# A change to a kernel

A Trainium2 kernel in raw Bass. Each change is traced through the code before it is run; then its result is given, and at the end why.

## The inputs

From the reference program:

~~~python
D_MODEL = 1024
BATCH = 1
SEQ = 1024
DEPTH = 1
N_MIXERS = 2
EPS = 1e-6
GDN_QK_HEADS = 8
GDN_V_HEADS = 16
GDN_HEAD_DIM = 128
GDN_CONV = 4
GDN_CHUNK = 64
GDN_QK_W = GDN_QK_HEADS * GDN_HEAD_DIM
GDN_V_W = GDN_V_HEADS * GDN_HEAD_DIM
GDN_CONV_W = 2 * GDN_QK_W + GDN_V_W
GDN_IN = GDN_CONV_W + GDN_V_W + 2 * GDN_V_HEADS
NSA_HEADS = 16
NSA_GROUPS = 4
NSA_HPG = NSA_HEADS // NSA_GROUPS
NSA_HEAD_DIM = 64
NSA_CMP_LEN = 32
NSA_CMP_STRIDE = 16
NSA_SLC_LEN = 64
NSA_TOP_K = 8
NSA_WINDOW = 512
NSA_QBLOCK = 128
NSA_Q_W = NSA_HEADS * NSA_HEAD_DIM
NSA_KV_W = NSA_GROUPS * NSA_HEAD_DIM
NSA_IN = 2 * NSA_Q_W + 6 * NSA_KV_W + 3 * NSA_HEADS
REL_BUCKETS = 32
REL_MAX_DIST = 128
NEG_INF = -1e30
N_HEADS_A = 4
HEAD_DIM_A = 64
W_A = N_HEADS_A * 2 * HEAD_DIM_A
N_HEADS_B = 4
HEAD_DIM_B = D_MODEL // 8
W_B = N_HEADS_B * HEAD_DIM_B
CONV_W = 4
Q_BLOCK = 128
MLSTM_CHUNK = 64
N_IN = 4 * W_A + 5 * W_B + 2 * N_HEADS_B + 2 * D_MODEL
_drawn_inputs = setup_inputs
def setup_inputs(seed=0):
    out = dict(first_inputs(seed))
    for name, value in second_inputs(seed + 1).items():
        if name != "x":
            out[name + "_2"] = value
    return out
def setup_inputs(seed=0):
    import zlib
    import numpy as np
    out = dict(_drawn_inputs(seed))
    spreads = {}
    factors = {'ada_b': 3.06}
    for name, (base, spread) in spreads.items():
        noise = np.random.default_rng([zlib.crc32(name.encode()), seed]).standard_normal(out[name].shape)
        drawn = base * np.exp(spread * noise) if base else spread * noise
        out[name] = jnp.asarray(drawn.astype(out[name].dtype))
    for name, factor in factors.items():
        out[name] = (out[name] * factor).astype(out[name].dtype)
    return out
~~~

## The kernel

This version passes the check below. Parts that the changes do not touch are left out, as marked.

~~~python
from contextlib import ExitStack
import numpy as np
import concourse.bass as bass
from concourse import mybir
F32 = mybir.dt.float32
F32R = mybir.dt.float32r
ALU = mybir.AluOpType
ACT = mybir.ActivationFunctionType
AX = mybir.AxisListType.X
P = 128
D = 1024
T = 1024
KD = D // P
NT = T // P
HALF = 512
EPS = 1e-6
QK_HEADS = 8
V_HEADS = 16
# ... lines 19 to 33 left out
def stage_norm(nc, ctx, io, keep):
    own = ExitStack()
    with own:
        def sb(name, shape, dt=F32):
            return own.enter_context(nc.sbuf_tensor(name, shape, dt))
        def ps(name):
            return own.enter_context(nc.psum_tensor(name, [P, HALF], F32))
        sem = nc.alloc_semaphore
# ... lines 42 to 57 left out
        h_hi, h_lo = keep["h_hi"], keep["h_lo"]
# ... lines 59 to 62 left out
        const_in = keep["const_in"]
        eps_set = keep["eps_set"]
# ... lines 65 to 80 left out
        def sync(sp, first_weights, next_weights, constants):
            sp.dma_start(cond[:], io["c"].broadcast_to([P, D])).then_inc(cond_in, 16)
            for dst, src in ((keep["ones"], io["ones"]), (keep["ident"], io["ident"])):
                sp.dma_start(dst[:], src).then_inc(const_in, 16)
            for k in range(KD):
                sp.dma_start(x_sb[:, k, :], io["xT"][:, k, :]).then_inc(x_in[k], 16)
            for dst, src in ((ada_b, io["ada_b"]), (g_col, io["norm_g"])):
                sp.dma_start(dst[:], src).then_inc(small_in, 16)
# ... lines 89 to 101 left out
        def scalar(act):
# ... lines 103 to 112 left out
            for i in range(2):
                nc.scalar.activation(rinv[:, i * HALF:(i + 1) * HALF], ps_ss[i][:], ACT.Ln,
                                     scale=1.0 / D, bias=keep["eps"][:, 0:1]).then_inc(ln_done, 1)
# ... lines 116 to 126 left out
        def tensor(pe, pieces):
            pe.wait_ge(const_in, 32)
            for j in range(KD // 2):
                pe.wait_ge(pair_done, j + 1)
                for i in range(2):
                    last = nc.tensor.matmul(ps_ss[i][:], keep["ones"][:], sq[:, 2 * j % 4, i * HALF:(i + 1) * HALF],
# ... lines 133 to 141 left out
        def vector(dve, split):
# ... lines 143 to 158 left out
            nc.vector.memset(keep["eps"][:], EPS).then_inc(eps_set, 1)
# ... lines 160 to 180 left out
        def vector_gate(dve):
# ... lines 182 to 185 left out
            nc.vector.tensor_tensor(keep["gate"][:], sums[:, 2 * KD:3 * KD], ada_b[:, 2 * KD:3 * KD], ALU.add
# ... lines 187 to 189 left out
N_CONV = [4] * QK_HEADS + [0]
Z_SHARE = (0, 2, 2, 1, 2, 1, 2, 1, 5)
CARRIED = (3, 5, 7)
JOB_AT = [1 + sum(N_CONV[:i]) + sum(Z_SHARE[:i]) for i in range(QK_HEADS + 2)]
SLOTS = NT + 2
AHEAD = 10
def plan(i):
# ... lines 197 to 204 left out
    def finish(s):
# ... lines 206 to 215 left out
        if j == 1 and N_CONV[i]:
            for m, (square, total, scale) in enumerate(((1, 5, 6), (7, 11, 14), (17, 22, 23), (24, 28, 30))):
                w = (m // 2, m % 2)
                behind.append((square, ("nsquare",) + w))
# ... lines 220 to 258 left out
    ahead = i < QK_HEADS
# ... lines 260 to 295 left out
def stage_deltanet(nc, ctx, io, keep, norm):
    own = ExitStack()
    with own:
        def sb(name, shape, dt=F32):
            return own.enter_context(nc.sbuf_tensor(name, shape, dt))
        def ps(name):
            return own.enter_context(nc.psum_tensor(name, [P, HALF], F32))
        sem = nc.alloc_semaphore
        h_hi, h_lo, ident, ones = keep["h_hi"], keep["h_lo"], keep["ident"], keep["ones"]
        w_raw, w_hi, w_lo, tri, conv_w, adt = (keep[n] for n in ("w_raw", "w_hi", "w_lo", "tri", "conv_w", "adt"))
# ... lines 306 to 314 left out
        U = sb("U", [P, NT, 2, P])
        AL = sb("AL", [P, BLK, BLK])
        UL = sb("UL", [P, BLK, BLK])
        lane_tmp = sb("lane_tmp", [P, 256])
        TD = sb("TD", [P, 2 * NT, 2 * BLK])
        PM = sb("PM", [P, 2 * NT, 2 * BLK])
        nsq = PM[:].rearrange("p u t -> p (u t)")[:, 0:HALF]
        nrm = [PM[:].rearrange("p u t -> p (u t)")[:, HALF:2 * HALF], sb("nrm", [P, HALF])[:]]
        S = sb("S", [P, 2, P])
        Dl = sb("Dl", [P, 2, P])
        vn = sb("vn", [P, 2, P])
        oT = sb("oT", [P, 2, 2, P])
        cols = sb("cols", [P, NT, 64])
        eg = sb("eg", [P, NT, V_HEADS])
        nbe = sb("nbe", [P, NT, V_HEADS])
        edl = sb("edl", [P, NT, 2])
        gl = sb("gl", [P, NT, 2])
        qbias = sb("qbias", [P, 2])
        p_job = [ps("p_job0"), ps("p_job1")]
        p_mone, p_mtwo, p_turn, p_pre = ps("p_mone"), ps("p_mtwo"), ps("p_turn"), ps("p_pre")
        p_head = [ps("p_head0"), ps("p_head1")]
        p_query = [p_mone, p_mtwo]
        grow = vb[:].rearrange("p a b c -> p (a b c)")[:, 0:T]
        gt0 = vb[:].rearrange("p a b c -> p (a b c)")[:, T:2 * T]
        gt1 = kd[:].rearrange("p a b c -> p (a b c)")[:, 0:T]
        N_IT = QK_HEADS + 1
        N_JOBS = JOB_AT[-1]
        plans = [plan(i) for i in range(N_IT)]
        cst = sem("b_cst")
        w_in = sem("b_w_in"); w_hi_done = sem("b_w_hi"); w_lo_done = sem("b_w_lo")
        half_done = sem("b_half"); evac_done = sem("b_evac"); conv_step = sem("b_conv")
        pad_set = sem("b_pad"); silu_done = sem("b_silu")
        nsq_done = sem("b_nsq"); nss_done = sem("b_nss"); nln = sem("b_nln"); nexp = sem("b_nexp"); nmul = sem("b_nmul")
        z_stored = [sem("b_zst0"), sem("b_zst1")]
        g_act = sem("b_gact"); g_dve = sem("b_gdve"); g_pe = sem("b_gpe"); g_out = sem("b_gout")
        rows_in = sem("b_rows")
        diff_done = sem("b_diff"); mask_done = sem("b_mask"); decay_done = sem("b_decay"); dbeta_done = sem("b_dbeta")
        edge_dve = sem("b_edged"); edge_act = sem("b_edgea"); gl_done = sem("b_gl"); qexp = sem("b_qexp"); qd_done = sem("b_qd")
        gram_ready = sem("b_gram"); gram_used = sem("b_gramu")
        v_ready = sem("b_vr"); vb_done = sem("b_vb"); k_ready = sem("b_kr"); kd_done = sem("b_kd")
        relayed = sem("b_relay"); al_in = sem("b_alin"); eye_in = sem("b_eyein"); lane_done = sem("b_lane")
        turned = sem("b_turned"); ul_out = sem("b_ulout"); diag_in = sem("b_diag"); u_zero = sem("b_uzero")
# ... lines 357 to 363 stand in the diff
        Uu = U[:].rearrange("p c a t -> p (c a) t")
        atu = at[:].rearrange("p c a t -> p (c a) t")
        TL = AL
        def job(i, j):
            return JOB_AT[i] + j
        def conv_dst(i, j):
            return (qv[:, 0, :], kT[:, i % 2, :], qv[:, 1, :], qv[:, 2, :])[j]
        def slot(i, c):
            return (NT * i + c) % SLOTS
        def gams(i, b):
            return gam[:, slot(i, 2 * b):slot(i, 2 * b) + 2]
        def job_bank(J, h):
            return (p_mone, p_mtwo)[h] if J == 1 else p_job[h]
        def k_bank(p):
            return p_job[1] if p else p_mone
        def z_head(i, j):
            return job(i, j) - 1 - sum(N_CONV[:i + (j >= 0)])
        def first_right(J):
            return [i for i in range(2, N_IT) if J == JOB_AT[i] - (i in CARRIED)]
        def before(J):
            i = max(i for i in range(N_IT) if JOB_AT[i] <= J)
            return i, J - JOB_AT[i]
        def blk(n):
            return slice(n * BLK, (n + 1) * BLK)
        def grid(bank, lo, hi, w, n0, n1):
            return bank[lo:hi, 0:(n1 - n0) * w].rearrange("p (u t) -> p u t", t=w)
        with nc.Block() as block:
            @block.sync
            def _(sp):
                def load(J):
                    if J >= 1:
                        sp.wait_ge(w_lo_done, J)
                    sp.dma_start(w_raw[:], io["w1"][J]).then_inc(w_in, 16)
                def constants():
                    for dst, src in ((tri[:], io["tri"]), (conv_w[:], io["conv_w"]),
                                     (adt[32:48, 0:2], io["adt"])):
                        sp.dma_start(dst, src).then_inc(cst, 16)
                norm["sync"](sp, load, lambda: load(2), constants)
                for i in range(N_IT):
                    g = i - 1
                    for s in plans[i]:
                        if s[0] == "weights" and 2 < job(i, s[1]) + 2 < N_JOBS:
                            load(job(i, s[1]) + 2)
                        elif s[0] == "bcast":
                            if i == 0:
                                sp.wait_ge(g_dve, 11)
                                sp.wait_ge(g_act, 5)
                                sp.dma_start(io["grows"][0:V_HEADS, :], grow[0:V_HEADS, :]).then_inc(g_out, 16)
                                sp.dma_start(io["grows"][V_HEADS:2 * V_HEADS, :], grow[32:48, :]).then_inc(g_out, 16)
# ... lines 413 to 418 left out
                            for kind in range(2):
                                for a in range(2):
                                    r = kind * V_HEADS + 2 * i + a
# ... lines 422 to 425 left out
                            sp.wait_ge(gram_used, 2 * (4 * p + b) + 1)
                            if p >= 1:
                                sp.wait_ge(al_in, 16 * p)
                            for n in range(NB):
                                first = n * 2 * NT + 4 * b
                                sp.dma_start(io["a_lanes"][first:first + 4].rearrange("u s t -> s u t"),
                                             atu[blk(n), 4 * b:4 * b + 4, blk(n)]).then_inc(relayed, 16)
                        elif s[0] == "lanes_in":
                            if g >= 1:
                                sp.wait_ge(ul_out, 32 * g)
                            sp.dma_start(UL[0:LANES], io["eye"]).then_inc(eye_in, 16)
                            sp.wait_ge(relayed, 16 * 4 * NB * (g + 1))
                            sp.dma_start(AL[0:LANES], io["a_lanes"]).then_inc(al_in, 16)
                        elif s[0] == "lanes_out":
                            sp.wait_ge(lane_done, N_LANE * (g + 1))
                            if g >= 1:
                                sp.wait_ge(diag_in, N_DIAG * g)
                            sp.dma_start(io["u_lanes"], UL[0:LANES]).then_inc(ul_out, 16)
                            sp.wait_ge(turned, g + 1)
                            sp.dma_start(io["t_lanes"], TL[0:LANES]).then_inc(ul_out, 16)
                        elif s[0] == "diag_in":
                            if g >= 1:
                                sp.wait_ge(solve_ready, 2 * NT * g)
                            else:
                                sp.wait_ge(u_zero, 2)
                            sp.wait_ge(ul_out, 32 * (g + 1))
                            for n in range(NB - 1):
                                cut = blk(1) if n == 1 else blk(0)
                                sp.dma_start(TD[blk(n), :, cut], io["t_lanes"][n * 2 * NT:(n + 1) * 2 * NT].rearrange(
                                    "u t s -> t u s")).then_inc(diag_in, 16)
                            for n in range(NB):
                                sp.dma_start(Uu[blk(n), :, blk(n)], io["u_lanes"][n * 2 * NT:(n + 1) * 2 * NT].rearrange(
                                    "u s t -> s u t")).then_inc(diag_in, 16)
                        elif s[0] == "zstore":
                            J = job(i, s[1])
                            sp.wait_ge(evac_done, 2 * J + 2)
                            sp.dma_start(io["z_scr"][z_head(i, s[1])], pre[:, J % 2, TAPS - 1:]
                                         ).then_inc(z_stored[z_head(i, s[1]) % 2], 16)
                        elif s[0] == "write":
                            g, c = i - 1, s[1]
                            sp.wait_ge(o_done, NT * g + c + 1)
                            sp.dma_start(io["o_scr"][2 * g:2 * g + 2, :, c * P:(c + 1) * P].rearrange("a p t -> p a t"),
# ... lines 468 to 474 stand in the diff
                nc.gpsimd.memset(U[:], 0.0).then_inc(u_zero, 1)
                nc.gpsimd.memset(TD[:], 0.0).then_inc(u_zero, 1)
                pool.wait_ge(cst, 48)
                for i in range(N_IT):
                    g = i - 1
                    for s in plans[i]:
                        if s[0] == "decay":
                            b = s[2]
                            pool.wait_ge(diff_done, 4 * i + b + 1)
                            x = gams(i, b).rearrange("p a b c -> p (a b) c")
                            nc.gpsimd.tensor_tensor(x, x, bc(tri[:], 1, 4), ALU.add).then_inc(mask_done, 1)
                        elif s[0] == "dexp":
                            b = s[2]
                            pool.wait_ge(decay_done, 4 * i + b + 1)
                            if i >= 1:
                                pool.wait_ge(merge_ready, 4 * g + 3)
                            else:
                                pool.wait_ge(rows_in, 64)
                            for a in range(2):
                                last = nc.gpsimd.tensor_tensor(
                                    at[:, 2 * b:2 * b + 2, a, :], gams(i, b)[:, :, a, :],
                                    rows[:, 0, a, 2 * b * P:(2 * b + 2) * P].rearrange("p (c t) -> p c t", c=2),
                                    ALU.mult)
                                if a == 1:
                                    last.then_inc(dbeta_done, 1)
                        elif s[0] == "queries":
                            pool.wait_ge(qexp, s[1] + 1)
                            pool.wait_ge(nmul, 4 * (s[1] + 1))
                            nc.gpsimd.tensor_tensor(qd[:], qd[:], bc(qv[:, 0, :], 1, 2), ALU.mult).then_inc(qd_done, 1)
            @block.scalar
            def _(act):
                def evac(J, h, func=ACT.Copy):
                    act.wait_ge(half_done, 2 * J + h + 1)
                    nc.scalar.activation(pre[:, J % 2, TAPS - 1 + h * HALF:TAPS - 1 + (h + 1) * HALF], job_bank(J, h)[:],
                                         func).then_inc(evac_done, 1)
                norm["scalar"](act)
                def first_tap(i, j):
                    nc.scalar.activation(conv_dst(i, j), pre[:, job(i, j) % 2, 0:T], ACT.Copy,
                                         scale=conv_w[:, i, j, 0:1]).then_inc(conv_step, 1)
                act.wait_ge(cst, 48)
                nc.scalar.preload_act_table_set(EXP_LN)
                nc.scalar.activation(adt[32:48, 0:1], adt[32:48, 0:1], ACT.Exp).then_inc(g_act, 1)
# ... lines 517 to 532 left out
                for i in range(N_IT):
                    g = i - 1
                    for s in plans[i]:
# ... lines 536 to 572 left out
                        elif s[0] == "nsquare":
                            w, h = s[1:]
                            m = 4 * i + 2 * w + h
                            src = (qv[:, 0, :] if w == 0 else kT[:, i % 2, :])[:, h * HALF:(h + 1) * HALF]
# ... lines 577 to 583 left out
                            nc.scalar.activation(nsq, src, ACT.Square).then_inc(nsq_done, 1)
                        elif s[0] == "norm":
# ... lines 586 to 592 left out
                            nc.scalar.activation(nrm[m % 2], p_pre[:], ACT.Ln, bias=keep["eps"][:, 0:1]).then_inc(nln, 1)
# ... lines 594 to 617 left out
                        elif s[0] == "merge":
                            q = s[1]
                            act.wait_ge(merge_ready, 4 * g + q + 1)
                            if q == 0:
                                act.wait_ge(nmul, 4 * min(i + 1, QK_HEADS))
# ... lines 623 to 642 left out
                        elif s[0] == "write":
# ... lines 644 to 646 left out
                            if m >= 2:
                                act.wait_ge(o_stored[c % 2], 16 * (m // 2))
# ... lines 649 to 799 left out
            def _(dve):
# ... lines 801 to 818 left out
                def tap(i, j, q):
                    dst = conv_dst(i, j)
                    dve.wait_ge(conv_step, 16 * i + 4 * j + q)
                    nc.vector.scalar_tensor_tensor(dst, pre[:, job(i, j) % 2, q:q + T], conv_w[:, i, j, q:q + 1], dst,
                                                   ALU.mult, ALU.add).then_inc(conv_step, 1)
                dve.wait_ge(cst, 48)
# ... lines 825 to 841 left out
                for i in range(N_IT):
                    g = i - 1
                    for s in plans[i]:
# ... lines 845 to 853 left out
                        elif s[0] == "norm":
                            w, h = s[1:]
                            m = 4 * i + 2 * w + h
                            src = (qv[:, 0, :] if w == 0 else kT[:, i % 2, :])[:, h * HALF:(h + 1) * HALF]
                            dve.wait_ge(nexp, m + 1)
                            nc.vector.tensor_tensor(src, src, nrm[m % 2], ALU.mult).then_inc(nmul, 1)
# ... lines 860 to 937 left out
                        elif s[0] == "merge":
                            q = s[1]
                            dve.wait_ge(merge_ready, 4 * g + q + 1)
                            if q == 0:
                                dve.wait_ge(nmul, 4 * min(i + 1, QK_HEADS))
# ... lines 943 to 983 left out
def stage_out(nc, io, keep, own):
    if True:
        def sb(name, shape, dt=F32):
            return own.enter_context(nc.sbuf_tensor(name, shape, dt))
        sem = nc.alloc_semaphore
        h_hi, h_lo, ones, eps, ident = (keep[n] for n in ("h_hi", "h_lo", "ones", "eps", "ident"))
        y2_hi = sb("y2_hi", [P, V_HEADS - KD - 2, T], F32R)
        y2_lo = sb("y2_lo", [P, V_HEADS - KD - 2, T], F32R)
        next_hi, next_lo = keep["m_hi"], keep["m_lo"]
        x1 = sb("x1", [P, KD, T])
        W3 = 3 * P
        w_raw = keep["m_raw"][:].rearrange("p (q c) -> p q c", q=2)
        w_hi = sb("wo_hi", [P, 2, W3], F32R)
        w_lo = sb("wo_lo", [P, 2, W3], F32R)
        ob = sb("ob", [P, 3, T])
        zb = sb("zb", [P, 3, T])
        sq = sb("sq3", [P, 2, T])
        sq_hi, sq_lo = (part[:, V_HEADS - KD - 4:V_HEADS - KD - 2, :] for part in (y2_hi, y2_lo))
        ones_r = sb("ones_r", [P, P], F32R)
        rinv = sb("rinv3", [P, T])
        nw = sb("nw", [P, 1])
        fg = sb("fg", [P, KD])
        np_col = sb("np_col", [P, KD])
        fn = sb("fn", [P, KD])
        both = sb("both", [P, KD])
        p_out = [own.enter_context(nc.psum_tensor(f"p_out{i}", [P, HALF], F32)) for i in range(6)]
        p_ss = [own.enter_context(nc.psum_tensor(f"p_ss{i}", [P, HALF], F32)) for i in range(2)]
        p_s2 = p_out[4:6]
        rin2 = ob[:, 0, :]
        eps2 = sb("eps2", [P, 1])
        total = ob[:, 1:3, :]
        hn = [zb[:, q, :] for q in range(3)]
        def y(part, n):
            low, middle, high = ((h_hi, next_hi, y2_hi), (h_lo, next_lo, y2_lo))[part]
            if n < KD:
                return low[:, n, :]
            return middle[:, n - KD, :] if n < KD + 2 else high[:, n - KD - 2, :]
        cst = sem("c_cst"); x_in = sem("c_x"); o_in = [sem(f"c_o{q}") for q in range(3)]; z_in = [sem(f"c_z{q}") for q in range(3)]
        sq_done = sem("c_sq"); sqhi_done = sem("c_sqhi"); sqlo_done = sem("c_sqlo"); ones_set = sem("c_ones"); ss_done = sem("c_ss"); ln_done = sem("c_ln"); rinv_done = sem("c_rinv")
        gz_done = sem("c_gz"); y_done = sem("c_y"); yhi_done = sem("c_yhi"); ylo_done = sem("c_ylo")
        w_in = [sem("c_w0"), sem("c_w1")]; whi_done = sem("c_whi"); wlo_done = sem("c_wlo"); w_used = sem("c_wu")
        bank_used = sem("c_bank")
        sq2 = sem("c_sq2"); ss2 = sem("c_ss2"); ln2 = sem("c_ln2"); ri2 = sem("c_ri2")
        hh = sem("c_hh"); hhi = sem("c_hhi"); hlo = sem("c_hlo"); fn_set = sem("c_fn"); both_set = sem("c_both"); added = sem("c_add"); rt_ready = sem("c_rt"); rc_done = sem("c_rc"); x1_out = sem("c_x1o")
# ... lines 1028 to 1035 stand in the diff
                sp.dma_start(ob[:, m % 3, :], io["o_scr"][m]).then_inc(o_in[m % 3], 16)
            def load_w(m):
                q, n = steps[m]
                c0, cn = first_ch[q] * P, CH_PASS[q] * P
                if m >= 2:
                    sp.wait_ge(wlo_done, m - 1)
# ... lines 1042 to 1053 stand in the diff
                load_w(m)
            sp.wait_ge(wlo_done, len(steps))
            next_load(0)
            for k in range(KD):
                if k == first_ch[2]:
                    next_load(1)
                sp.wait_ge(bank_used, 2 * (k + 1))
                sp.dma_start(io["x1_scr"][k], x1[:, k, :]).then_inc(x1_out, 16)
            next_load(2)
            sp.wait_ge(x1_out, 16 * KD)
            sp.wait_ge(hlo, KD)
            sp.wait_ge(rc_done, 2)
        def scalar(act):
            def squares(k):
                act.wait_ge(both_set, 5)
                act.wait_ge(bank_used, 2 * (k + 1))
                for r in range(2):
                    if 2 <= k < KD - 1:
                        act.wait_ge(added, 2 * (k - 2) + r + 1)
                    elif k < 2:
                        act.wait_ge(ylo_done, V_HEADS)
                        act.wait_ge(ss_done, V_HEADS)
                    dst = total[:, r, :] if k == 0 else zb[:, r, :] if k == KD - 1 else sq[:, r, :]
                    nc.scalar.activation(dst, x1[:, k, :], ACT.Square,
                                         scale=(1.0 if r else both[:, k:k + 1])).then_inc(sq2, 1)
            nc.scalar.preload_act_table_set(EXP_LN)
            def square(n):
                act.wait_ge(o_in[n % 3], 16 * (n // 3 + 1))
                if n >= 2:
                    act.wait_ge(ss_done, n - 1)
# ... lines 1084 to 1095 stand in the diff
                    act.wait_ge(y_done, n)
                for i in range(2):
                    nc.scalar.activation(rinv[:, i * HALF:(i + 1) * HALF], p_ss[i][:], ACT.Ln,
                                         scale=1.0 / DH, bias=eps[:, 0:1]).then_inc(ln_done, 1)
                act.wait_ge(ln_done, 2 * n + 2)
                nc.scalar.activation(rinv[:], rinv[:], ACT.Exp, scale=-0.5).then_inc(rinv_done, 1)
                if n + 2 < V_HEADS:
                    square(n + 2)
                act.wait_ge(y_done, n + 1)
                nc.scalar.activation(y(0, n), zb[:, n % 3, :], ACT.Copy).then_inc(yhi_done, 1)
            for k in range(KD):
                squares(k)
            act.wait_ge(ss2, 1)
            for i in range(2):
                nc.scalar.activation(rin2[:, i * HALF:(i + 1) * HALF], p_s2[i][:], ACT.Ln, scale=1.0 / D,
                                     bias=eps2[:, 0:1]).then_inc(ln2, 1)
            act.wait_ge(ln2, 2)
            nc.scalar.activation(rin2, rin2, ACT.Exp, scale=-0.5).then_inc(ri2, 1)
            for k in range(KD):
                act.wait_ge(hh, k + 1)
                nc.scalar.activation(h_hi[:, k, :], hn[k % 3], ACT.Copy).then_inc(hhi, 1)
                if k == 1:
                    act.wait_ge(y_done, V_HEADS)
                    act.wait_ge(ss2, 2)
                    for i in range(2):
                        nc.scalar.activation(rinv[:, i * HALF:(i + 1) * HALF], p_ss[i][:], ACT.Ln, scale=1.0 / D,
                                             bias=eps[:, 0:1]).then_inc(ln2, 1)
                if k == 2:
                    act.wait_ge(ln2, 4)
                    nc.scalar.activation(rinv[:], rinv[:], ACT.Exp, scale=-0.5).then_inc(ri2, 1)
            act.wait_ge(rt_ready, 1)
            for i in range(2):
                nc.scalar.activation(keep["rin_col"][:, 4 * i:4 * i + 4], p_ss[i][:, 0::P], ACT.Copy
                                     ).then_inc(rc_done, 1)
            act.wait_ge(x1_out, 16 * KD)
            act.wait_ge(rc_done, 2)
        def tensor(pe, next_pieces):
            def sums(n):
                pe.wait_ge(sqlo_done, n + 1)
                if n >= 1:
                    pe.wait_ge(ln_done, 2 * n)
                for i in range(2):
                    cut = slice(i * HALF, (i + 1) * HALF)
# ... lines 1139 to 1144 left out
            def final_sums(r, part):
                bank = (p_s2, p_ss)[r]
                src = (total, sq, zb)[part]
                if part == 0:
                    pe.wait_ge(added, 2 * (KD - 3) - 1 + r)
                    pe.wait_ge(ln_done, 2 * V_HEADS)
# ... lines 1151 to 1153 left out
                for i in range(2):
                    last = nc.tensor.matmul(bank[i][:], ones[:], src[:, r, i * HALF:(i + 1) * HALF],
# ... lines 1156 to 1158 left out
            for m, (q, n) in enumerate(steps):
                if q == 2 and n == V_HEADS - 1:
# ... lines 1161 to 1164 left out
                for c in range(CH_PASS[q]):
                    if q == 0 and c == 2 and n + 2 < V_HEADS:
                        sums(n + 2)
                    hi, lo = w_hi[:, m % 2, c * P:(c + 1) * P], w_lo[:, m % 2, c * P:(c + 1) * P]
                    for i in range(2):
# ... lines 1170 to 1175 left out
                        last = nc.tensor.matmul(bank[:], lo, y(0, n)[:, cut], start=False,
                                                stop=(n == V_HEADS - 1))
# ... lines 1178 to 1191 left out
                next_pieces(k)
        def vector(dve, next_split):
            def drain(q):
                dve.wait_ge(w_used, V_HEADS * (q + 1))
                dve.wait_ge(x_in, 16)
                for c in range(CH_PASS[q]):
                    ch = first_ch[q] + c
                    for i in range(2):
                        cut = slice(i * HALF, (i + 1) * HALF)
                        nc.vector.scalar_tensor_tensor(x1[:, ch, cut], p_out[2 * c + i][:],
                                                       keep["gate"][:, ch:ch + 1], x1[:, ch, cut],
                                                       ALU.mult, ALU.add).then_inc(bank_used, 1)
            def low(k):
                dve.wait_ge(hhi, k + 1)
                nc.vector.tensor_tensor(h_lo[:, k, :], hn[k % 3], h_hi[:, k, :].bitcast(F32),
                                        ALU.subtract).then_inc(hlo, 1)
            def add_squares(k):
                for r in range(2):
                    dve.wait_ge(sq2, 2 * k + r + 1)
                    if k >= 2:
                        dve.wait_ge(added, 2 * (k - 2) + r + 1)
                    nc.vector.tensor_tensor(total[:, r, :], total[:, r, :], sq[:, r, :], ALU.add
                                            ).then_inc(added, 1)
            def split(m):
                q = steps[m][0]
                cn = CH_PASS[q] * P
                dve.wait_ge(w_in[m % 2], 16 * (m // 2 + 1))
                if m >= 2:
                    dve.wait_ge(w_used, m - 1)
                nc.vector.tensor_copy(w_hi[:, m % 2, 0:cn], w_raw[:, m % 2, 0:cn]).then_inc(whi_done, 1)
                dve.wait_ge(whi_done, m + 1)
                nc.vector.tensor_tensor(w_lo[:, m % 2, 0:cn], w_raw[:, m % 2, 0:cn],
                                        w_hi[:, m % 2, 0:cn].bitcast(F32), ALU.subtract).then_inc(wlo_done, 1)
            def gated(n):
                z = zb[:, n % 3, :]
                dve.wait_ge(o_in[n % 3], 16 * (n // 3 + 1))
                dve.wait_ge(z_in[n % 3], 16 * (n // 3 + 1))
                nc.vector.scalar_tensor_tensor(z, ob[:, n % 3, :], nw[:, 0:1], z,
                                               ALU.mult, ALU.mult).then_inc(gz_done, 1)
            def low_square(n):
                dve.wait_ge(sqhi_done, n + 1)
                if n >= 2:
# ... lines 1234 to 1241 stand in the diff
            dve.wait_ge(both_set, 2)
            nc.vector.tensor_scalar_add(both[:], both[:], EPS).then_inc(both_set, 1)
            dve.wait_ge(fn_set, 1)
            low_square(0)
            gated(0)
            low_square(1)
            for m, (q, n) in enumerate(steps):
                if q == 0:
                    z = zb[:, n % 3, :]
                    dve.wait_ge(gz_done, n + 1)
                    dve.wait_ge(rinv_done, n + 1)
                    nc.vector.tensor_tensor(z, z, rinv[:], ALU.mult).then_inc(y_done, 1)
                split(m)
                if q == 0:
                    if n + 2 < V_HEADS:
                        low_square(n + 2)
                    dve.wait_ge(yhi_done, n + 1)
                    nc.vector.tensor_tensor(y(1, n), z, y(0, n).bitcast(F32), ALU.subtract).then_inc(ylo_done, 1)
                    if n + 1 < V_HEADS:
                        gated(n + 1)
                elif n == 0:
                    drain(q - 1)
                elif q == 2 and n % 2 and 1 <= n // 2 < first_ch[2]:
                    add_squares(n // 2)
            dve.wait_ge(w_used, 2 * V_HEADS + KD + 2)
            next_split(0)
            drain(len(CH_PASS) - 1)
            next_split(1)
            dve.wait_ge(ri2, 1)
            dve.wait_ge(bank_used, 2 * KD)
            dve.wait_ge(sq2, 2 * KD)
            dve.wait_ge(ss2, 2)
            for k in range(KD):
                if k >= 3:
                    dve.wait_ge(hlo, k - 2)
                nc.vector.scalar_tensor_tensor(hn[k % 3], x1[:, k, :], fn[:, k:k + 1], rin2,
                                               ALU.mult, ALU.mult).then_inc(hh, 1)
                if k:
                    low(k - 1)
            low(KD - 1)
            dve.wait_ge(x1_out, 16 * KD)
            dve.wait_ge(rc_done, 2)
# ... lines 1284 to 1359 left out
def stage_mix(nc, io, keep, own):
    if True:
        def sb(name, shape, dt=F32):
            return own.enter_context(nc.sbuf_tensor(name, shape, dt))
        def ps(name, n=HALF):
            return own.enter_context(nc.psum_tensor(name, [P, n], F32))
        sem = nc.alloc_semaphore
        h_hi, h_lo, ident, ones = keep["h_hi"], keep["h_lo"], keep["ident"], keep["ones"]
        DV = DH + 1
        w_raw, w_hi, w_lo = keep["m_raw"], keep["m_hi"], keep["m_lo"]
# ... lines 1370 to 1421 left out
        cst = sem("d_cst"); lq_in = sem("d_lq")
# ... lines 1423 to 1466 left out
        def sync(sp, next_load):
            for dst, src in ((tri[:], io["tri"]), (conv_w[:], io["conv_w2"]), (bif[0:4, :], io["bif"])):
                sp.dma_start(dst, src).then_inc(cst, 16)
# ... lines 1470 to 1519 left out
        def scalar(act):
# ... lines 1521 to 1533 left out
            for i in range(N_IT):
                g = i - 1
                o, n = order[i]
                for s in plans[i]:
# ... lines 1538 to 1571 left out
                    elif s[0] == "silu":
                        dst = (qb, kb)[s[1]][:, i % 2, :]
                        act.wait_ge(conv_step, 8 * i + 4 * (s[1] + 1))
                        nc.scalar.activation(dst, dst, ACT.Silu).then_inc(silu_done, 1)
# ... lines 1576 to 1609 left out
                    elif s[0] == "cols":
# ... lines 1611 to 1614 left out
                        src = bank[:].rearrange("p (t c) -> p t c", c=P)
                        cut = slice(4 * h, 4 * h + 4)
                        if w == 0:
                            if g >= 1:
                                act.wait_ge(app_ready, NT * g)
                            nc.scalar.activation(va[:, cut, :], src, ACT.Copy).then_inc(cols_done, 1)
                        elif w == 1:
# ... lines 1622 to 1624 left out
                            nc.scalar.activation(v1[:, cut, 0:P], src, ACT.Copy).then_inc(cols_done, 1)
# ... lines 1626 to 1657 left out
        def tensor(pe):
            for i in range(N_IT):
                g = i - 1
                o, n = order[i]
                for s in plans[i]:
# ... lines 1663 to 1673 left out
                    elif s[0] == "cols":
# ... lines 1675 to 1684 left out
                        src = (vaT[:], vbT[:], kb[:, g % 2, :])[w]
                        for t in range(4):
                            last = nc.tensor.transpose(p_t[o[s] % 2][:, t * P:(t + 1) * P],
                                                       src[:, (4 * h + t) * P:(4 * h + t + 1) * P], ident[:])
# ... lines 1689 to 1751 left out
        def vector(dve):
# ... lines 1753 to 1761 left out
            dve.wait_ge(cst, 48)
# ... lines 1763 to 1795 left out
            for i in range(N_IT):
                g = i - 1
                o, n = order[i]
                for s in plans[i]:
                    if s[0] == "weights" and 3 < s[1] + 1:
                        split(dve, s[1] + 1)
                    elif s[0] == "tap":
                        j, q = s[1:]
                        base = 8 * i + 4 * j
                        dst = (qb, kb)[j][:, i % 2, :]
                        if q == 0:
# ... lines 1807 to 1809 left out
                            nc.vector.tensor_scalar(dst, pre[:, 0:T], conv_w[:, i, j, 0:1], None,
                                                    ALU.mult).then_inc(conv_step, 1)
                        else:
                            dve.wait_ge(conv_step, base + q)
                            nc.vector.scalar_tensor_tensor(dst, pre[:, q:q + T], conv_w[:, i, j, q:q + 1], dst,
# ... lines 1815 to 1911 left out
def stage_merge(nc, io, keep, own, mix):
    if True:
        def sb(name, shape, dt=F32):
            return own.enter_context(nc.sbuf_tensor(name, shape, dt))
        def ps(name):
            return own.enter_context(nc.psum_tensor(name, [P, HALF], F32))
        sem = nc.alloc_semaphore
        h_hi, h_lo, ident, ones, eps = (keep[n] for n in ("h_hi", "h_lo", "ident", "ones", "eps"))
# ... lines 1920 to 1923 left out
        w_raw = [keep["m_raw"][:], e_raw[:]]
        w_hi, w_lo = keep["m_hi"], keep["m_lo"]
# ... lines 1926 to 1935 left out
        cst = sem("e_cst"); nys = sem("e_nys"); in_a = [sem("e_ina0"), sem("e_ina1")]; in_g = sem("e_ing")
# ... lines 1937 to 1959 left out
        def sync(sp):
            sp.dma_start(ny[:], io["norm_y"]).then_inc(cst, 16)
# ... lines 1962 to 2001 left out
        def scalar(act):
            def square(n):
                if n < HA:
                    act.wait_ge(in_a[n % 2], 16 * (n // 2 + 1))
                else:
                    act.wait_ge(ob_done, n - HA + 1)
                if n >= 1:
                    act.wait_ge(ss_done, n)
                nc.scalar.activation(sq[:], ab[:, n % 2, :], ACT.Square).then_inc(sq_done, 1)
            def gate(J, dst):
                G = J if J < KD else KD + MERGE_JOBS[J][1]
                act.wait_ge(job_done, J + 1)
                for i in range(2):
                    nc.scalar.activation(dst[:, i * HALF:(i + 1) * HALF], banks[2 * (G % 2) + i][:],
# ... lines 2016 to 2022 left out
            square(0)
            for n in range(NY):
# ... lines 2025 to 2033 left out
                if n + 1 < NY:
                    square(n + 1)
# ... lines 2036 to 2149 left out
        def vector(dve):
# ... lines 2151 to 2174 left out
            dve.wait_ge(cst, 16)
# ... lines 2176 to 2227 left out
            for t in range(NT):
# ... lines 2229 to 2231 left out
                for i in range(2):
                    c = slice(i * HALF, (i + 1) * HALF)
                    last = nc.vector.scalar_tensor_tensor(fin[t % 2][:, c], banks[4 + 2 * (t % 2) + i][:],
                                                          keep["rin_col"][:, t:t + 1], fgr[:, c],
# ... lines 2236 to 2250 left out
def stage_after(nc, ctx, io, keep):
    first, second, third = ExitStack(), ExitStack(), ExitStack()
    with ExitStack() as front:
        for name, shape, dt in (("m_raw", [P, KD * P], F32), ("m_hi", [P, 2, KD * P], F32R),
                                ("m_lo", [P, 2, KD * P], F32R)):
            keep[name] = front.enter_context(nc.sbuf_tensor(name, shape, dt))
        with first:
            out = stage_out(nc, io, keep, first)
        with second:
            mix = stage_mix(nc, io, keep, second)
        with third:
            merge = stage_merge(nc, io, keep, third, mix)
# ... lines 2263 to 2319 left out
def _layout(inputs):
    a = {k: np.asarray(v) for k, v in inputs.items()}
    qk, vw = QK_HEADS * DH, V_HEADS * DH
    first = [[(0, 2 * qk + 2 * vw, 16), (32, 2 * qk + 2 * vw + 16, 16)]]
    conv = []
    for g in range(QK_HEADS + 1):
        if g < QK_HEADS:
# ... lines 2327 to 2336 left out
    second += [[(0, at2[name] + head * P, P)] for name, head in MIX_LIST[1:]]
    win2, cqk = a["w_in_2"][0], a["conv_qk_2"][0]
    gate0 = gates2 + 2 * HB
    ga = _tiles(win2, [[(0, gate0 + c * P, P)] for c in range(KD)])
    gb = _tiles(win2, [[(0, gate0 + D + c * P, P)] for c in range(KD)])
    wab = np.concatenate([_tiles(a["w_a_2"][0], [[(0, c * P, P)] for c in range(KD)]),
                          _tiles(a["w_b_2"][0], [[(0, c * P, P)] for c in range(KD)])], axis=2)
    m = {
        "xT": a["x"][0].transpose().reshape(KD, P, T).transpose(1, 0, 2),
        "c": a["c"].reshape(1, D),
        "ada_w": a["ada_w"][0][:, 0:2 * D].reshape(D, 2, KD, P).transpose(2, 3, 1, 0),
        "ada_g": a["ada_w"][0][:, 2 * D:].reshape(D, KD, P).transpose(1, 2, 0),
        "ada_b": _col(a["ada_b"][0]),
        "norm_g": _col(a["norm_g"][0]),
        "w1": _tiles(a["gdn_w_in"][0], first),
        "conv_w": np.stack([np.stack([cw[:, c:c + P].transpose() for c in own], axis=1) for own in conv], axis=1),
        "norm_w": _col(a["gdn_norm_w"][0]),
        "w_out": a["gdn_w_out"][0],
        "final_g": _col(a["final_g"]),
        "final_row": a["final_g"].reshape(1, D),
        "norm_pre": _col(a["norm_pre_2"][0]),
        "w2": _tiles(win2, second),
        "conv_w2": np.stack([np.stack([cqk[:, i * P:(i + 1) * P].transpose(),
                                       cqk[:, wb + i * P:wb + (i + 1) * P].transpose()], axis=1)
                             for i in range(HB)], axis=1),
        "bif": np.stack([a["b_if_2"][0, HB:], a["b_if_2"][0, :HB]], axis=1),
        "lq": a["lambda_qk_2"].reshape(1, 4 * DA),
        "w3": np.stack([{"ga": ga, "gb": gb, "ab": wab}[what][c] for what, c in MERGE_JOBS]),
        "norm_y": np.concatenate([_col(a["norm_a_2"][0]), _col(a["norm_b_2"][0])], axis=1),
        "w_out2": a["w_out_2"][0],
        "norm_post": a["norm_post_2"],
        "adt": np.stack([a["gdn_a_log"][0], a["gdn_dt_bias"][0]], axis=1),
    }
    m.update(_constants())
    return {k: np.ascontiguousarray(v) for k, v in m.items()}
def build(nc, io):
    with ExitStack() as ctx:
        def sb(name, shape, dt=F32):
            return ctx.enter_context(nc.sbuf_tensor(name, shape, dt))
        keep = {
            "ident": sb("ident", [P, P]), "ones": sb("ones", [P, P]), "eps": sb("eps", [P, 1]),
            "gate": sb("gate", [P, KD]), "rin_col": sb("rin_col", [P, NT]),
# ... lines 2379 to 2384 stand in the diff
                                    ("w_lo", [P, 2, KD * P], F32R), ("tri", [P, P], F32),
                                    ("conv_w", [P, QK_HEADS, 4, TAPS], F32), ("adt", [P, 3], F32)):
                keep[name] = front.enter_context(nc.sbuf_tensor(name, shape, dt))
            stage_deltanet(nc, ctx, io, keep, stage_norm(nc, ctx, io, keep))
        stage_after(nc, ctx, io, keep)
SCRATCH = {
    "grows": (2 * V_HEADS, T),
    "a_lanes": (LANES, BLK, BLK),
    "u_lanes": (LANES, BLK, BLK),
    "t_lanes": (LANES, BLK, BLK),
    "z_scr": (V_HEADS, P, T),
    "o_scr": (V_HEADS, P, T),
    "x1_scr": (KD, P, T),
    "mrows": (2 * HB, T),
    "g_scr": (3 * HB, P, T),
    "a_scr": (HA + HB, P, T),
}
def kernel(**inputs):
    import concourse.bacc as bacc
    from concourse.bass_utils import run_bass_kernel_spmd
    arrays = _layout(inputs)
    nc = bacc.Bacc("TRN2", target_bir_lowering=False, num_devices=1)
    io = {}
    for name, a in arrays.items():
        io[name] = nc.dram_tensor("in_" + name, a.shape, F32, kind="ExternalInput").ap()
    for name, shape in SCRATCH.items():
        io[name] = nc.dram_tensor(name, shape, F32, kind="Internal").ap()
    io["out"] = nc.dram_tensor("out_x", (T, D), F32, kind="ExternalOutput").ap()
    build(nc, io)
    r = run_bass_kernel_spmd(nc, [{"in_" + name: a for name, a in arrays.items()}], core_ids=[0])
    return r.results[0]["out_x"].reshape(1, T, D)
~~~

## The check

Each version is built for the chip and then run in the instruction-level simulator with its race detector on. The run must end, and the outputs must be finite and agree with the reference within bounds. A version can fail by a data race, a semaphore race, a deadlock, NaN or inf, wrong values, a read of memory that it has not written, or a refusal by the build. The simulator fills memory that was never written with NaN and refuses most reads of bytes that still belong to an earlier tile.

## Change 1, to the kernel above

~~~diff
--- before.py
+++ after.py
@@ -357,7 +357,7 @@
         merge_ready = sem("b_mready"); merge_act = sem("b_mact"); merge_dve = sem("b_mdve")
         read_ready = sem("b_read"); d_done = sem("b_d"); solve_ready = sem("b_solve"); vn_done = sem("b_vn")
         write_ready = sem("b_write"); state_ready = sem("b_state"); s_done = sem("b_s"); o_done = sem("b_o")
-        o_stored = [sem("b_os0"), sem("b_os1")]
+        o_stored = [sem("b_os0"), keep["o_stored"]]
         N_LANE = 2 * (BLK - 1)
         N_DIAG = 16 * (2 * NB - 1)
         N_ACT, N_DVE = 5, 4
@@ -468,7 +468,7 @@
                                          oT[:, c % 2]).then_inc(o_stored[c % 2], 16)
                 for q in range(2):
                     sp.wait_ge(z_stored[q], 16 * V_HEADS // 2)
-                    sp.wait_ge(o_stored[q], 16 * QK_HEADS * NT // 2)
+                sp.wait_ge(o_stored[0], 16 * QK_HEADS * NT // 2)
             @block.gpsimd
             def _(pool):
                 pool.wait_ge(norm["gate_set"], 1)
@@ -1028,8 +1028,6 @@
         steps = [(q, n) for q in range(len(CH_PASS)) for n in range(V_HEADS)]
         first_ch = [sum(CH_PASS[:q]) for q in range(len(CH_PASS))]
         def sync(sp, next_load):
-            for dst, src in ((nw, io["norm_w"]), (fg, io["final_g"]), (np_col, io["norm_pre"])):
-                sp.dma_start(dst[:], src).then_inc(cst, 16)
             def load_o(m):
                 if m >= 3:
                     sp.wait_ge(gz_done, m - 2)
@@ -1042,12 +1040,16 @@
                 sp.dma_start(w_raw[:, m % 2, 0:cn], io["w_out"][n * P:(n + 1) * P, c0:c0 + cn]
                              ).then_inc(w_in[m % 2], 16)
             load_o(0)
+            load_o(1)
+            sp.wait_ge(keep["o_stored"], 16 * QK_HEADS * NT // 2)
+            for dst, src in ((nw, io["norm_w"]), (fg, io["final_g"]), (np_col, io["norm_pre"])):
+                sp.dma_start(dst[:], src).then_inc(cst, 16)
             for m in range(len(steps)):
                 if m < V_HEADS:
                     if m >= 3:
                         sp.wait_ge(ylo_done, m - 2)
                     sp.dma_start(zb[:, m % 3, :], io["z_scr"][m]).then_inc(z_in[m % 3], 16)
-                if m + 1 < V_HEADS:
+                if 2 <= m + 1 < V_HEADS:
                     load_o(m + 1)
                 if m == 6:
                     sp.dma_start(x1[:], io["xT"]).then_inc(x_in, 16)
@@ -1084,12 +1086,12 @@
                 nc.scalar.activation(sq[:, n % 2, :], ob[:, n % 3, :], ACT.Square).then_inc(sq_done, 1)
                 act.wait_ge(sq_done, n + 1)
                 nc.scalar.activation(sq_hi[:, n % 2, :], sq[:, n % 2, :], ACT.Copy).then_inc(sqhi_done, 1)
+            square(0)
+            square(1)
             act.wait_ge(both_set, 3)
             nc.scalar.activation(both[:], both[:], ACT.Ln).then_inc(both_set, 1)
             act.wait_ge(both_set, 4)
             nc.scalar.activation(both[:], both[:], ACT.Exp, scale=0.5).then_inc(both_set, 1)
-            square(0)
-            square(1)
             for n in range(V_HEADS):
                 act.wait_ge(ss_done, n + 1)
                 if n >= 1:
@@ -1234,8 +1236,8 @@
                     dve.wait_ge(ss_done, n - 1)
                 nc.vector.tensor_tensor(sq_lo[:, n % 2, :], sq[:, n % 2, :], sq_hi[:, n % 2, :].bitcast(F32),
                                         ALU.subtract).then_inc(sqlo_done, 1)
+            dve.wait_ge(cst, 48)
             nc.vector.tensor_copy(ones_r[:], ones[:]).then_inc(ones_set, 1)
-            dve.wait_ge(cst, 48)
             nc.vector.tensor_tensor(fn[:], fg[:], np_col[:], ALU.mult).then_inc(fn_set, 1)
             nc.vector.memset(eps2[:], EPS * EPS).then_inc(both_set, 1)
             nc.vector.tensor_tensor(both[:], fg[:], fg[:], ALU.mult).then_inc(both_set, 1)
@@ -2379,6 +2381,7 @@
             "h_hi": sb("h_hi", [P, KD, T], F32R), "h_lo": sb("h_lo", [P, KD, T], F32R),
             "const_in": ctx.enter_context(nc.semaphore("const_in")),
             "eps_set": ctx.enter_context(nc.semaphore("eps_set")),
+            "o_stored": ctx.enter_context(nc.semaphore("o_stored")),
         }
         with nc.cleanup_on_exit(), ExitStack() as front:
             for name, shape, dt in (("w_raw", [P, KD * P], F32), ("w_hi", [P, 2, KD * P], F32R),
~~~

### Trace

1. Hunks in order.
- The odd entry of `o_stored` becomes `keep["o_stored"]` instead of `sem("b_os1")`.
- SP's tail in the first block drops the final wait on the odd entry. It keeps `z_stored[0/1]` and `o_stored[0]`.
- `stage_out` sync: the DMAs of `nw`, `fg`, `np_col` (`cst`) move behind `load_o(0)`, `load_o(1)` and a wait for 512. The loop's guard becomes `2 <= m + 1`.
- ACT: `square(0)` and `square(1)` precede the `both` work.
- DVE: `wait_ge(cst, 48)` precedes the `ones_r` copy.
- `build` creates `o_stored` in `ctx`.

2. Which stores can still be in flight? There are 8·8 = 64 writes, m = 8g + c, split 32 and 32 by parity. ACT's writer does `act.wait_ge(o_stored[c % 2], 16 * (m // 2))` for m >= 2. At m = 1 no wait is needed. At m = 31 it waits 240, the first 15 odd stores. At m = 63 it waits 496, the first 31. The 32nd is issued only after `o_done` 64, so its increments cannot fill that count. Only g = 7, c = 7 stays open at the block's end: it reads `oT[:, 1]` and writes `o_scr[14:16, :, 896:1024]`.

3. Does an early load read those DRAM bytes? `load_o(0)` and `load_o(1)` read heads 0 and 1, finished at g = 0. `load_o(2)` onward follow SP's wait for 16·8·8/2 = 512 = 32·16. Heads 14 and 15 are therefore ordered.

4. Is the semaphore cleared while counting? `cleanup_on_exit` encloses the first stages, but this semaphore is entered in `ctx` beside `const_in`, before that context. Its last increment precedes SP's wait for 512. One name leaves and one enters, and nothing printed reuses it for another count.

5. What SBUF does stage_out write before the wait is known everywhere? SP fills `ob` slots 0 and 1. ACT writes `sq[:, 0:2]` and `sq_hi`, which lies in `y2_hi`. The remaining question is whether `oT[:, 1]` lies under any of these.

6. Stage_out offsets from the common base, in bytes: `m_raw/m_hi/m_lo` 20480; `y2` pair to 69632; `x1` to 102400; `wo` pair to 108544; `ob` to 120832; `zb` to 133120; `sq` to 141312; `ones_r` to 141824; `rinv` to 145920.

7. Deltanet's lines 306 to 314 are left out, so its offset can only be estimated. Front: 20480 + 512 + 512 + about 32 = 21536. Shapes suggested by the uses: `pre` 8216, `qv` 12288, `kT`, `vb`, `kd`, `at`, `qd` 8192 each, `gam` 10240, `rows` 16384, giving 109624. With BLK 32: `U` 8192, `AL` and `UL` 8192, `lane_tmp` 1024, `TD` and `PM` 8192, `nrm` 2048, `S/Dl/vn` 3072, giving 140344. Slot 0 of `oT` is 140344 to 141368 and touches `sq`; the kept `o_stored[0]` wait covers it. Slot 1 is 141368 to 142392, under `ones_r` and `rinv`, about 56 bytes beyond `sq`. The estimate fits the early writes, though narrowly.

8. Are the writes over slot 1 ordered? `ones_r` now follows `cst` 48, whose DMAs are issued after SP's 512. `rinv` is written after `ss_done`, which needs PE, which needs `sqlo_done`, which DVE issues after `cst`. The `nw`, `fg`, `np_col` DMAs follow the wait; `both`, `fn` and `eps2` follow `cst`. `zb`, the weights and `x1` are loaded later by SP. That chain closes.

9. Could the reorder lock? SP: `load_o(0)` and `load_o(1)` have no `gz_done` wait; 512 depends only on issued stores; then come the constants. ACT: squares 0 and 1 need `o_in[0]` and `o_in[1]` at 16, and neither has the `n >= 2` wait. DVE raises `both_set` to 3 without waiting on ACT, then ACT takes it to 4 and 5. No cycle.

10. Is each `ob` slot loaded the right number of times? m = 0 skips, m = 1 loads head 2, m = 2 loads head 3 after `gz_done` 1, m = 14 loads head 15. That is 16 loads, and the `o_in` targets 16·(n//3 + 1) stand.

11. Values are unchanged: `ones_r` is still complete before `ones_set`, and `Square` and `Copy` do not read `both`. Per the Trainium skill's DMA page, the full increment means the data landed, so 512 after all stores is sound.

12. Forecast: a pass. The riskiest access is ACT's early write of `sq` while the last `oT` store reads; slot 1 appears to start just past `sq`, and the `cst` chain guards `ones_r` and `rinv`. The unseen allocations leave a data race as the main doubt.

Verdict before the run: it passes the check (chance of passing: 80 in 100).

### Result

The version passed the check.

## Why change 1 passed

A near version read memory that it had not written, or went out of bounds:

~~~text
RuntimeError: Attempt to read data for sbuf tensor oT (id: 51) accessed memory that's potentially conflicting with
  - ones_r (line 987, 
~~~

From that version to this one:

~~~diff
--- before.py
+++ after.py
@@ -1237,6 +1237,6 @@
                 nc.vector.tensor_tensor(sq_lo[:, n % 2, :], sq[:, n % 2, :], sq_hi[:, n % 2, :].bitcast(F32),
                                         ALU.subtract).then_inc(sqlo_done, 1)
+            dve.wait_ge(cst, 48)
             nc.vector.tensor_copy(ones_r[:], ones[:]).then_inc(ones_set, 1)
-            dve.wait_ge(cst, 48)
             nc.vector.tensor_tensor(fn[:], fg[:], np_col[:], ALU.mult).then_inc(fn_set, 1)
             nc.vector.memset(eps2[:], EPS * EPS).then_inc(both_set, 1)
~~~

The risk is the SBUF that `stage_out` reuses while the last odd store still reads `oT[:, 1]`. The change drops SP's wait `sp.wait_ge(o_stored[q], 16 * QK_HEADS * NT // 2)` for q = 1. It moves the full count, 16·8·8/2 = 512, into `stage_out`, after `load_o(0)` and `load_o(1)`.

The near version's message names the pair: a read of `oT` against `ones_r`. There `nc.vector.tensor_copy(ones_r[:], ones[:])` stood before `dve.wait_ge(cst, 48)`, so nothing on DVE held it behind the store. In this version the wait comes first. The three `cst` DMAs are issued by SP only after `sp.wait_ge(keep["o_stored"], ...)`, so `cst` at 48 implies that all 32 odd stores have landed. The code gives this chain; the Trainium skill's DMA page says that the full increment means landed data.

The kernel before the change could copy early because SP waited for both parities inside the first block; that this held DVE back rests on the block's end joining the engines, which is not printed.

The other early writes, `ob` slots 0 and 1, `sq` and `sq_hi`, have no such wait. The passing run reported no overlap for them; their distance from `oT[:, 1]` rests on left-out allocations.

On a chip. No chip run of this version is shown, and a pass in the simulator leaves that open.

The trace in hindsight. Step 8 decided it: `ones_r` "now follows `cst` 48, whose DMAs are issued after SP's 512", the exact pair in the message. The other counts hold: 64 stores, 32 odd, waits of 240 and 496, 16 loads of `ob`, offsets 141312 to 141824 for `ones_r`. Step 7 rests on left-out allocations and a guessed BLK of 32; the message supports only its overlap of `oT` with `ones_r`. Step 4's view that nothing reuses or clears the semaphore rests on the printed lines alone. The pass reports no fault for the `sq` or `ob` slots; whether they might reach slot 1 still rests on the left-out allocations.

To carry over. When a wait for a store's completion moves from a block's end into the next stage, list each engine's first writes to reused SBUF and check that each follows that wait through a semaphore chain, is otherwise ordered behind the store, or lies clear of the store's source.
